# A change to a kernel

A Trainium2 kernel in Tile. Each change is traced through the code before it is run; then its result is given, and at the end why.

## The inputs

From the reference program:

~~~python
D_MODEL = 1024
BATCH = 1
SEQ = 2048
DEPTH = 1
DEC_BATCH = 8
DEC_SEQ = 1
PAST_LEN = 8192
PAGE_SIZE = 128
HEAD_DIM = 64
MIX_WIDTH = D_MODEL
A_HEADS = MIX_WIDTH // 2 // HEAD_DIM
B_HEADS = MIX_WIDTH // 2 // HEAD_DIM
B_KV_HEADS = 2
B_GROUP = B_HEADS // B_KV_HEADS
DILATED_CONFIGS = ((128, 1), (512, 4), (2048, 16))
BAND = 128
A_WINDOW = 2048
B_WINDOW = 128
ROT_DIM = HEAD_DIM // 4
ROPE_THETA = 500000.0
ALPHA = (2 * DEPTH) ** 0.25
BETA = (8 * DEPTH) ** -0.25
LN_EPS = 1e-5
A_W = A_HEADS * HEAD_DIM
B_W = B_HEADS * HEAD_DIM
B_KV_W = B_KV_HEADS * HEAD_DIM
IN_SPLITS = (A_W, A_W, A_W, A_W, B_W, B_KV_W, B_KV_W, B_W)
IN_WIDTH = sum(IN_SPLITS)
SPLIT_IDX = tuple(int(c) for c in np.cumsum(IN_SPLITS)[:-1])
kernel_name = "hymba_dilated_swa_sink_deepnorm_step"
_drawn_inputs = setup_inputs
def setup_inputs(seed: int = 0) -> dict:
    key = jax.random.key(seed)
    ks = jax.random.split(key, 9)
    buf_a = min(A_WINDOW, PAST_LEN)
    buf_b = min(B_WINDOW, PAST_LEN)
    x_prompt = jax.random.normal(ks[0], (BATCH, SEQ, D_MODEL), jnp.float32)
    x_sample = jax.random.normal(ks[1], (DEC_BATCH, DEC_SEQ, D_MODEL), jnp.float32)
    cache_a_kv = jax.random.normal(ks[2], (DEPTH, DEC_BATCH, buf_a, 2, A_HEADS, HEAD_DIM), jnp.float32)
    cache_b_kv = jax.random.normal(ks[3], (DEPTH, DEC_BATCH, buf_b, 2, B_KV_HEADS, HEAD_DIM), jnp.float32)
    w_in = jax.random.normal(ks[4], (DEPTH, D_MODEL, IN_WIDTH), jnp.float32) * D_MODEL ** -0.5
    attn_sinks = 0.5 * jax.random.normal(ks[5], (DEPTH, B_HEADS), jnp.float32)
    w_o = jax.random.normal(ks[6], (DEPTH, MIX_WIDTH, D_MODEL), jnp.float32) * (MIX_WIDTH ** -0.5 * BETA)
    ln_g = 1.0 + 0.05 * jax.random.normal(ks[7], (DEPTH, D_MODEL), jnp.float32)
    ln_b = 0.05 * jax.random.normal(ks[8], (DEPTH, D_MODEL), jnp.float32)
    return {"x_prompt": x_prompt, "x_sample": x_sample, "cache_a_kv": cache_a_kv, "cache_b_kv": cache_b_kv,
            "w_in": w_in, "attn_sinks": attn_sinks, "w_o": w_o, "ln_g": ln_g, "ln_b": ln_b}
def setup_inputs(seed=0):
    import zlib
    import numpy as np
    out = dict(_drawn_inputs(seed))
    spreads = {}
    factors = {'cache_a_kv': 2.667, 'attn_sinks': 200.0, 'cache_b_kv': 5.086}
    for name, (base, spread) in spreads.items():
        noise = np.random.default_rng([zlib.crc32(name.encode()), seed]).standard_normal(out[name].shape)
        drawn = base * np.exp(spread * noise) if base else spread * noise
        out[name] = __import__('jax').numpy.asarray(drawn.astype(out[name].dtype))
    for name, factor in factors.items():
        out[name] = (out[name] * factor).astype(out[name].dtype)
    return out
~~~

## The kernel

This version passes the check below. Parts that the changes do not touch are left out, as marked.

~~~python
from contextlib import ExitStack
from itertools import count
import numpy as np
import concourse.bass as bass
import concourse.tile as tile
from concourse import mybir
from concourse._compat import with_exitstack
F32 = mybir.dt.float32
F32R = mybir.dt.float32r
AF = mybir.ActivationFunctionType
OP = mybir.AluOpType
AX = mybir.AxisListType
D = 1024
SEQ = 2048
NS = 8
TOK = SEQ + NS
CHUNKS = [(0, 384), (384, 384), (768, 384), (1152, 384), (1536, 256), (1792, 264)]
# ... lines 18 to 24 left out
TILES = ["K0", "K1", "QX0", "QX1", "QB0", "QB1", "QB2", "KA0", "KA1", "KA2",
         "QA0", "QA1", "QA2"] + ["G%d" % i for i in range(8)]
KT = ["KA0", "KA1", "KA2", "K0", "K1"]
CHAINS = {1: 16, 4: 4, 16: 1}
RATE_A, RATE_B = 4600, 4600
LEAD = 12000
# ... lines 31 to 36 stand in the diff
    return bass.AP(tensor=t.tensor, offset=t.offset + off, ap=[list(a) for a in ap])
@with_exitstack
def hymba_step(ctx, tc, xt, xs, xr, wq, wv, wo, tab, msk, ident, diag, sinks, lng, lnb,
               kca, vca, kcb, vcb, y, kto, vo):
# ... lines 41 to 46 stand in the diff
    dr = ctx.enter_context(tc.tile_pool(name="dr", bufs=1, space=bass.MemoryType.DRAM))
    qb = dr.tile([64, 8, TOK], F32, name="qb")
    qa = dr.tile([64, 8, TOK], F32, name="qa")
    ks = dr.tile([64, 10, TOK], F32, name="ks")
    vs = dr.tile([5, SEQ, 128], F32, name="vs")
    gs = dr.tile([8, 128, SEQ], F32, name="gs")
# ... lines 53 to 58 stand in the diff
    mixS = const.tile([128, 8, 32], F32, name="mixS")
    G.memset(mixS, 0.0)
    snk = const.tile([128, 8], F32, name="snk")
    slot, due = [0], []
    class Later:
        def __init__(self, fn, steps):
            self.fn, self.at = fn, slot[0] + steps
            due.append(self)
        def run(self):
            if self.fn:
                fn, self.fn = self.fn, None
                fn()
# ... lines 71 to 77 left out
    def soon(fn, steps=1):
        return Later(fn, steps) if steady else fn()
    steady = []
    def split(h, l, x, lo):
# ... lines 82 to 95 stand in the diff
                V.tensor_copy(h[:, k0:k0 + 4], w)
                G.tensor_sub(l[:, k0:k0 + 4], w, h[:, k0:k0 + 4].bitcast(F32))
# ... lines 98 to 103 stand in the diff
            xh, xl = x(kt)
            for a, b in ((w[0], xh), (w[0], xl), (w[1], xh)):
                T.matmul(p[:, :n], a[:, kt, :], b, start=k == 0, stop=k == 23)
                k += 1
    def in_quarters(p, n, terms):
        per = len(terms) // 4
        for i in range(per):
            for e in range(len(terms[0])):
                for j in range(4):
                    a, b = terms[j * per + i][e]
# ... lines 114 to 127 stand in the diff
            S.activation(t[:, :n], src, AF.Copy)
            src = t[:, :n]
        soon(lambda: store(src, name, c0, n))
    def emit_k(pool, width, src, name, c0, n, copy=True):
        if copy:
            t = pool.tile([128, width], F32, name="kf", tag="ra")
            S.activation(t[:, :n], src, AF.Copy)
            src = t[:, :n]
        dma(kto[KT.index(name), :, c0:c0 + n], src)
        store(src, name, c0, n)
    def store(w, name, c0, n):
        for r0, r1, head, dim, per in rows_of(name):
            nh = (r1 - r0) // per
# ... lines 141 to 147 stand in the diff
    xscope = ExitStack()
    xp = xscope.enter_context(tc.tile_pool(name="xp", bufs=1, side="right"))
    wv1 = xscope.enter_context(tc.tile_pool(name="wv1", bufs=1))
    def load_wv(pool, stage, gi, ks=8):
        h = pool.tile([128, 8, VG[gi][1]], F32R, name="wvh")
        l = pool.tile([128, 8, VG[gi][1]], F32R, name="wvl")
        part_wv(stage, gi, h, l, range(ks))
# ... lines 155 to 157 left out
        for k0 in ks:
# ... lines 159 to 162 left out
    with tc.tile_pool(name="wp", bufs=2) as wp, tc.tile_pool(name="pw", bufs=2) as pw:
        X = [[kept.tile([128, 8, n], F32R, name="x%s4" % a, tag="w%d" % i) if ci == 4 else xp.tile([128, 8, n], F32R, name="x%s%d" % (a, ci))
              for i, a in enumerate("hl")] for ci, (_, n) in reversed(list(enumerate(CHUNKS[:5])))][::-1]
        X5 = [[kept.tile([128, 2, XC], F32R, name="x%s5" % a, tag="p%s%d" % (a, k)) for a in "hl"] for k in range(4)]
        def x_of(ci, kt):
            return [t[:, kt % 2] for t in X5[kt // 2]] if ci == 5 else [t[:, kt] for t in X[ci]]
        def load_x(ci, steps=(0, 2, 4, 6, 8)):
            c0, n = CHUNKS[ci]
            for k0, k1 in zip(steps, steps[1:]):
                t = pw.tile([128, 2, NC], F32, name="xin", bufs=4)[:, :k1 - k0]
# ... lines 173 to 176 left out
        def load_w(i, between=None):
            h = wp.tile([128, 8, 128], F32R, name="wh")
            l = wp.tile([128, 8, 128], F32R, name="wl")
            for k0 in range(0, 8, 4):
                w = wp.tile([128, 4, 128], F32, name="w", bufs=2)
                dma(w, wq[i][:, k0:k0 + 4])
                V.tensor_copy(h[:, k0:k0 + 4], w)
                (V if between else G).tensor_sub(l[:, k0:k0 + 4], w, h[:, k0:k0 + 4].bitcast(F32))
# ... lines 185 to 190 stand in the diff
            products(p, W[i], lambda kt: [t[:, :n] for t in x_of(ci, kt)], n)
            return p[:, :n]
        def rope(i, ci, isk):
            c0, n = CHUNKS[ci]
            ct = pw.tile([128, 2, NC], F32, name="ct")
            dma(ct[:, :, :n], tab[1 if isk else 0][:, :, c0:c0 + n])
# ... lines 197 to 200 left out
            a = pw.tile([128, NC], F32, name="ra")
            b = pw.tile([128, NC], F32, name="rb")
            c = pw.tile([128, NC], F32, name="rc")
            d = pw.tile([128, NC], F32, name="rd")
# ... lines 205 to 220 left out
        dma(idt, ident)
        dma(snk, dram(sinks, 0, [[0, 128], [1, 8]]))
        for oi, i in enumerate(order):
# ... lines 224 to 230 stand in the diff
                            dma(xd[a, :, :, x0:x0 + xn], X[ci][a].bitcast(F32))
# ... lines 232 to 237 stand in the diff
                if i == order[-1] and ci == 2:
                    wv_first = load_wv(wv1, pw, 0)
                if i < 4:
                    rope(i, ci, i == 0)
                else:
                    p = project(i, ci, ("mm", "s", "pt", "o")[ci % 4])
                    EMIT[TILES[i][0]](pw, NC, p, TILES[i], c0, n)
    def sample(nm, sp, sk):
        A = nm == "a"
        w, nb, wv_ = (385, 3, 512) if A else (129, 1, 128)
        quarters = [slice(32 * j, 32 * j + 32) for j in range(4)]
# ... lines 249 to 251 left out
        for src, n in ((qa if A else qb, 4), (ks, 4 if A else 1)):
            f = sp.tile([128, n, NS], F32, name="newf", bufs=2)
            for a in range(2):
                r = slice(64 * a, 64 * a + 64)
                if A:
                    dma(f[r], src[:, 0 if src is qa else 2:].rearrange("d (p a) t -> a d p t", a=2)[a, :, :, SEQ:TOK])
                else:
                    dma(f[r], src[:, n * a:n * a + n, SEQ:TOK])
# ... lines 260 to 265 stand in the diff
            for a in range(2):
                r, ns = slice(64 * a, 64 * a + 64), slice(4 * t, 4 * t + 4)
                o = z[r, ns, :, 8 * t + a] if A else z[r, ns, 8 * t + 4 * a:8 * t + 4 * a + 4]
                G.tensor_scalar(o, q[r, :, ns].rearrange("p i n -> p n i"), -0.125, None, op0=OP.mult)
        if A:
            z = z.rearrange("p n i c -> p n (i c)")
# ... lines 272 to 289 stand in the diff
        V.tensor_reduce(m[:, 0:1], p[:, :w], axis=AX.X, op=OP.min)
        if not A:
            V.tensor_scalar(m[:, 1:2], snc, -1.0, None, op0=OP.mult)
            V.tensor_tensor(m[:, 0:1], m[:, 0:1], m[:, 1:2], op=OP.min)
        S.activation(pe, p[:, :w], AF.Exp, scale=-1.0, bias=m[:, 0:1], accum_out=m[:, 2:3])
        if A:
            V.scalar_tensor_tensor(m[:, 3:4], pe[:, w - 1:w], 2.0, m[:, 2:3], op0=OP.mult, op1=OP.add)
# ... lines 297 to 304 left out
        pt = ps.tile([128, 512], F32, name="spt", tag="mm")
        for j in range(nb):
            T.transpose(pt[:, j * 128:j * 128 + 128], pe[:, j * 128:j * 128 + 128], idt)
        th = sp.tile([128, nb, 128], F32, name="th")
        S.activation(th, pt[:, :nb * 128].rearrange("p (a b) -> p a b", b=128), AF.Copy)
        while A and not turned:
# ... lines 311 to 317 stand in the diff
            for pi in range(nb):
                if A:
# ... lines 320 to 332 stand in the diff
            V.tensor_mul(o3, o.rearrange("p (g d) -> p g d", d=64), own[:, t, :, None].to_broadcast([128, g, 64]))
            V.tensor_reduce(od[:, t], os.rearrange("p (g d) -> p d g", d=64), axis=AX.X, op=OP.add)
        while A and len(fresh) < 2:
            yield "wait"
        vx = od[:, 2]
        V.memset(vx, 0.0)
        for n in range(NS):
# ... lines 340 to 345 stand in the diff
        T.transpose(pt[:64, :128], vx, idt)
        pv = pt[:64, :128].rearrange("p (j t i a) -> p a i t j", j=4, t=4, a=2)
        for a in range(2):
            o = mixS[64 * a:64 * a + 64, (0 if A else 4):(4 if A else 8), :8].rearrange("p i (t j) -> p i t j", t=2)
            for t in range(2):
                V.tensor_copy(o[:, :, t], pv[:, a, :, t])
    with xscope, tc.tile_pool(name="spa", bufs=1, reuse_waits="tile") as sp, \
            tc.tile_pool(name="ska", bufs=1, reuse_waits="tile") as sk, \
            tc.tile_pool(name="wv2", bufs=1, reuse_waits="tile") as wv2, \
            tc.tile_pool(name="pv", bufs=2, reuse_waits="tile") as pw:
# ... lines 356 to 361 left out
        for gi, (h0, w) in enumerate(VG):
            wvh, wvl = wvp[gi]
            for tb in VO[gi]:
# ... lines 365 to 381 left out
                for kt in () if new else range(8):
                    ci = max(i for i in range(6) if CHUNKS[i][0] <= tb * 128)
# ... lines 384 to 411 left out
        for _ in news:
            pass
    early.close()
    late = ctx.enter_context(ExitStack())
    ps = late.enter_context(tc.tile_pool(name="ps2", bufs=2, space=bass.MemoryType.PSUM, reuse_waits="tile"))
    wscope = ctx.enter_context(ExitStack())
    kp = ctx.enter_context(tc.tile_pool(name="kp", bufs=2, reuse_waits="tile"))
    ot = ctx.enter_context(tc.tile_pool(name="ot", bufs=1, reuse_waits="tile"))
    ascope = ctx.enter_context(ExitStack())
    at = ascope.enter_context(tc.tile_pool(name="at", bufs=2, reuse_waits="tile"))
    mk = at.tile([128, 3, 256], F32, name="mk", bufs=1)
    def stream(passes):
        with tc.tile_pool(name="gw", bufs=1, side="right", reuse_waits="tile") as gw, \
                tc.tile_pool(name="gx", bufs=2, side="right", reuse_waits="tile") as gx, \
                tc.tile_pool(name="go", bufs=2, side="right", reuse_waits="tile") as go, ExitStack() as fourth:
            g4 = fourth.enter_context(tc.tile_pool(name="g4", bufs=1, side="right", reuse_waits="tile"))
            news = None
            place = count(4)
# ... lines 430 to 447 stand in the diff
            for i in (2, 3):
                weights(i, passes[0][i])
            for pi, names in enumerate(passes):
                more = passes[pi + 1] if pi + 1 < len(passes) else []
                if not more:
                    fourth.close()
                    sp = fourth.enter_context(tc.tile_pool(name="spb", bufs=1, side="right", reuse_waits="tile"))
                    sk = fourth.enter_context(tc.tile_pool(name="skb", bufs=1, side="right", reuse_waits="tile"))
                    news = sample("b", sp, sk)
                route = list(range(8))[::1 if pi % 2 else -1]
                for c, c2 in zip(route, route[1:] + [None]):
                    c0 = 256 * c
                    n = TOK - c0 if c == 7 else 256
                    x, nxt = nxt, []
                    for i, name in enumerate(names):
# ... lines 463 to 470 stand in the diff
                                T.matmul(p[:, :n], a[:, kt, :], b[:, kt % 2, :n], start=kt + e == 0, stop=kt == 7 and e == 2)
                                yield n / 2.4
                        EMIT[name[0]](go, XC, p[:, :n], name, c0, n)
                        if name[0] == "Q":
                            queries.append(name)
                        if news:
                            next(news, None)
# ... lines 478 to 484 stand in the diff
            for _ in news:
                pass
    queries, wo_parts = [], {}
    turn = count()
    ready, merged, resident, rest, first = [], [], [], [], {}
    class Mixed:
        def __init__(self, pool, tb, kts, z, bufs, hbufs, here=None):
            self.kts, self.here, self.cols = kts, here, slice(tb * 128, tb * 128 + 128)
            nk = len(kts)
            self.i = next(turn) % 2 if z == "e" else 0
            self.tile = lambda a, d, n: (
                kept.tile([128, 4, 128], d, name="m" + a, tag="p%s%d" % ("hl"["hltg".index(a) % 2], "hltg".index(a) // 2 * 2 + self.i))
                if z == "e" else pool.tile([128, nk, 128], d, name="m" + a + z, bufs=n))[:, :nk]
            self.hbufs = hbufs
            self.g = self.tile("g", F32, bufs)
            dma(self.g, gs[kts[0]:kts[-1] + 1, :, self.cols].rearrange("k p t -> p k t"))
            self.t = self.tile("t", F32, bufs)
            if here is None:
                dma(self.t, ms[kts[0]:kts[-1] + 1, :, self.cols].rearrange("k p t -> p k t"))
        def parts(self):
            h, l = [self.tile(a, F32R, self.hbufs) for a in "hl"]
# ... lines 506 to 516 left out
        for kt in m:
# ... lines 518 to 530 left out
    def norm(pool, gb, mv, x, R, tb, after=None):
# ... lines 532 to 539 left out
        if tb in PT:
# ... lines 541 to 548 left out
        dma(y[tb * 128:tb * 128 + R], x[:R])
    def load_wo(pool, stage, kt, *more):
        wo_parts[kt] = Parts(pool, stage, wo[:, kt].rearrange("p (a b) -> p a b", b=128), "wo%d" % kt, *more)
    def late_wo(kt):
        pool, tag, bufs = {4: (ot, "oT2", 1), 5: (kp, "v", 2), 6: (kp, "k", 2), 7: (kp, "q", 2)}[kt]
        t = pool.tile([128, 2, 8, 128], F32R, name="wl%d" % kt, tag=tag, bufs=bufs)
        load_wo(None, at, kt, "F", (t[:, 0], t[:, 1]), 2)
# ... lines 556 to 562 stand in the diff
        oe = wscope.enter_context(tc.tile_pool(name="oe", bufs=1, side="right", reuse_waits="tile"))
        ahead = lambda tb: Mixed(None, tb, range(3 if len(ready) < 4 else 4), "e", 0, 0)
        far = ahead(0)
# ... lines 566 to 568 left out
        nxt = near.parts()
        near = far
        for tb in range(16):
# ... lines 572 to 574 left out
            if tb < 15:
                nxt = near.parts()
            near = far
            x = oe.tile([128, D], F32, name="xe", bufs=3)
            dma(x, xr[tb * 128:tb * 128 + 128])
            for nh in range(2):
                p = ps.tile([128, 512], F32, name="po", tag="mm", bufs=2)
# ... lines 582 to 588 stand in the diff
        for tb in range(2):
            m = Mixed(None, tb, rest[tb], "e", 0, 0)
            dma(xx[:, tb], zs[tb * 128:tb * 128 + 128])
            yield None
            yield None
            first[tb] = xx[:, tb], m.parts()
    MI = {16: 0, 4: 1, 1: 2}
    PB, PA = (1,), (16, 4, 1)
    class Job:
        def __init__(self, of, d, si, last, vals):
            self.of, self.d, self.si, self.last, self.vals = of, d, si, last, vals
            self.P, self.T, self.Q = {}, {}, {}
        def fetch_v(self):
# ... lines 602 to 619 stand in the diff
            q = self.of.q
            if self.d == 16:
                self.Q[g] = q[:, g * 512:g * 512 + 512]
                return
            o = at.tile([128, 512], F32, name="qo", bufs=2)
# ... lines 625 to 653 left out
                sm = at.tile([128, 256], F32, name="sm", bufs=3)
# ... lines 655 to 665 left out
        def turn(self, g, bi):
            bank = self.banks(g)[bi]
            k = sum(len(ns) for _, ns in bank)
            pt = ps.tile([128, 2, k, 128], F32, name="ps_pt", tag="pt", bufs=1)
            for h in range(2):
                j = 0
                for c, ns in bank:
                    for n in ns:
# ... lines 674 to 680 stand in the diff
                V.tensor_copy(t, pt)
            self.T[g, bi] = t
        def values(self, g):
            o = ps.tile([128, 512], F32, name="ps_o", tag="o", bufs=1)
            v = self.vals[0]
            begun = [False, False]
            for bi, bank in enumerate(self.banks(g)):
# ... lines 688 to 699 left out
        def evacuate(self, g):
            o = self.ob
            if self.d not in self.of.o:
                self.of.o[self.d] = ot.tile([128, SEQ], F32, name="oT%d" % self.si, bufs=2 if self.si < 2 else 1)
            dst = self.of.o[self.d]
            if self.d == 16:
                S.activation(dst[:, g * 512:g * 512 + 512], o, AF.Copy)
            elif self.d == 4:
# ... lines 708 to 734 stand in the diff
        def __init__(self, pair, isb):
            pats = PB if isb else PA
            self.pair, self.isb = pair, isb
            self.jobs = [Job(self, d, i, i == len(pats) - 1, vb if isb else []) for i, d in enumerate(pats)]
        def begin(self):
            n = len(self.jobs)
            self.st = at.tile([128, 3, 2, 2, 16], F32, name="st")
            self.o = {}
            self.sd = dr2.tile([2, n, 2, SEQ], F32, name="sd%d" % n)
            self.fd = dr2.tile([2, n, SEQ], F32, name="fd%d" % n)
    def statistics(job):
        pst = ps.tile([128, 512], F32, name="pst", tag="pt", bufs=1)
        T.transpose(pst[:64, :128], job.of.st[:, job.si].rearrange("p a b c -> p (a b c)"), idt)
        stT = at.tile([64, 128], F32, name="stT")
        V.tensor_copy(stT, pst[:64, :128])
        yield
# ... lines 751 to 764 stand in the diff
        mn = at.tile([128, 2, 16], F32, name="mn", bufs=1)
        w = at.tile([128, 2, 2, 16], F32, name="wts", bufs=1)
        dn = at.tile([128, 2, 16], F32, name="dn", bufs=1)
        V.scalar_tensor_tensor(mn, sk, -1.0, m, op0=OP.mult, op1=OP.min)
        V.tensor_sub(w[:, 0], mn, m)
        V.tensor_add(w[:, 1], mn, sk)
        S.activation(w, w, AF.Exp)
        yield
        V.tensor_mul(dn, w[:, 0], den)
        V.tensor_add(dn, dn, w[:, 1])
        V.reciprocal(dn, dn)
        V.scalar_tensor_tensor(w[:, 0], w[:, 0], 0.5, dn, op0=OP.mult, op1=OP.mult)
        yield
        pst = ps.tile([128, 512], F32, name="pst", tag="pt", bufs=1)
        T.transpose(pst[:32, :128], w[:, 0].rearrange("p a b -> p (a b)"), idt)
        stT = at.tile([64, 128], F32, name="stT")
# ... lines 781 to 787 stand in the diff
        fd = job.of.fd
        kt, o = 4 + job.of.pair, job.of.o[1]
        F = ot.tile([128, SEQ], F32, name="F1", tag="oT1", bufs=2)
        for c in range(0, 4, 4 if kt < 7 else 1):
            wide = 512 if kt == 7 else SEQ
            for a in range(2):
                dma(F[a * 64:a * 64 + 64, c * 512:c * 512 + wide],
                    dram(fd, a * SEQ + c * 512, [[0, 64], [1, wide]]))
        yield
        yield
        for c in range(4):
            cc = slice(c * 512, c * 512 + 512)
# ... lines 800 to 812 stand in the diff
        dn = at.tile([128, 2, 16], F32, name="dn", bufs=1)
        w = at.tile([128, 2, 3, 16], F32, name="wts", bufs=1)
        wd = at.tile([128, 2, 16], F32, name="wd", bufs=1)
        V.tensor_tensor(mn, sc[:, :, 0, 0], sc[:, :, 1, 0], op=OP.min)
        V.tensor_tensor(mn, mn, sc[:, :, 2, 0], op=OP.min)
        for pi in range(3):
            V.tensor_sub(w[:, :, pi], mn, sc[:, :, pi, 0])
        S.activation(w, w, AF.Exp)
        yield
        V.tensor_mul(dn, w[:, :, 0], sc[:, :, 0, 1])
        for pi in range(1, 3):
            V.tensor_mul(wd, w[:, :, pi], sc[:, :, pi, 1])
            V.tensor_add(dn, dn, wd)
        V.reciprocal(dn, dn)
# ... lines 827 to 833 stand in the diff
        Fs = []
        def fetch(c):
            F = at.tile([128, 3, 256], F32, name="F", bufs=2)
            for a in range(2):
                dma(F[a * 64:a * 64 + 64],
# ... lines 839 to 860 stand in the diff
        yield from out_early()
    follow = others()
    next(follow)
    debt = 0.0
    def advance(ns):
        nonlocal debt
        debt += ns
        while debt > 0:
            t = next(follow, None)
            if t is None:
                debt = 0.0
                break
            debt -= t
    pairs = [Pair(p, isb) for isb in (False, True) for p in range(4)]
    jobs = [j for p in pairs for j in p.jobs]
    starts = [4 * jobs.index(p.jobs[0]) for p in pairs]
    N = 4 * len(jobs)
    loads = {}
    for before, p in zip(pairs, pairs[1:]):
# ... lines 880 to 912 stand in the diff
            if new:
                if i in starts:
                    new.of.begin()
                new.scores(i % 4)
            if old:
                old.values((i - 2) % 4)
            if new:
                new.weights(i % 4, range(3))
# ... lines 921 to 927 stand in the diff
            for sl in range(4):
                if mid and sl * nb % 4 == 0:
                    mid.turn((i - 1) % 4, sl * nb // 4)
                if new and sl < 2:
                    new.weights(i % 4, ((3, 4, 5), (6, 7))[sl])
                if sl == 2 and i + 1 < N:
                    jobs[(i + 1) // 4].fetch_q((i + 1) % 4)
                if mid:
                    advance((RATE_B if i > starts[4] else RATE_A) / 4)
# ... lines 937 to 943 stand in the diff
    ascope.close()
    for _ in follow:
        pass
    late.close()
    ps = ctx.enter_context(tc.tile_pool(name="ps3", bufs=2, space=bass.MemoryType.PSUM, reuse_waits="tile"))
    with tc.tile_pool(name="ol", bufs=1, reuse_waits="tile") as ol:
# ... lines 950 to 954 left out
        late = None
        for i, tb in enumerate([16] + list(range(16))):
            if tb == 16:
                V.tensor_mul(mixS[:, :, :NS], mixS[:, :, :NS], sgS)
            R = 8 if tb == 16 else 128
# ... lines 960 to 990 left out
            late = (ol, gb, mv, x, R, tb)
        norm(*late)
def rows_of(name):
# ... lines 994 to 1000 left out
    head = {"QB": 0, "QA": 8, "KA": 2}[name[:2]]
    return [(0, 128, head, 16 + 16 * t, 16)]
def _constants():
# ... lines 1004 to 1014 left out
    msk = np.zeros((128, 3, 256), np.float32)
# ... lines 1016 to 1025 left out
def _own():
    r = np.arange(128)
    own = np.zeros((128, 20), np.float32)
    for t in range(2):
        at = r[r % 32 // 8 == t]
# ... lines 1031 to 1033 left out
def kernel(**inputs):
# ... lines 1035 to 1050 left out
        for r0, r1, head, dim, per in rows_of(name):
# ... lines 1052 to 1059 left out
    wq = np.stack([w[:, c].reshape(8, 128, 128).transpose(1, 0, 2) for c in cols])
    vc = np.concatenate([np.arange(128) + off["vB"], np.arange(512) + off["vA"]])
    wv = w[:, vc].reshape(8, 128, 640).transpose(1, 0, 2)
    wo = f["w_o"][0].reshape(8, 128, D).transpose(1, 0, 2)
    tab, msk = _constants()
# ... lines 1065 to 1067 left out
    kca = ka.reshape(NS, 384, 4, 128).transpose(0, 3, 2, 1)
    vca = ca[:, rows, 1].reshape(NS, 3, 128, 512)
    kcb = cb[:, :, 0].reshape(NS, 128, 128).transpose(2, 0, 1)
    vcb = cb[:, :, 1].reshape(NS, 128, 128).transpose(1, 0, 2)
# ... lines 1072 to 1082 left out
    for name, a in ins.items():
        a = np.ascontiguousarray(a)
        arrays["in_" + name] = a
        args.append(nc.dram_tensor("in_" + name, a.shape, mybir.dt.from_np(a.dtype), kind="ExternalInput").ap())
    for name, shape in (("y", (TOK, D)), ("kto", (5, 128, TOK)), ("vo", (TOK, 640))):
        args.append(nc.dram_tensor("out_" + name, shape, F32, kind="ExternalOutput").ap())
# ... lines 1089 to 1091 left out
    yy, kt, vv = r["out_y"], r["out_kto"], r["out_vo"]
# ... lines 1093 to 1098 left out
        for r0, r1, head, dim, per in rows_of(name):
            nh = (r1 - r0) // per
            kh[head:head + nh, dim:dim + per] = kt[j, r0:r1].reshape(per, nh, TOK).transpose(1, 0, 2)
    kt = kh
    kp = kt[:, :, :SEQ].transpose(2, 0, 1)[inv]
# ... lines 1104 to 1111 left out
~~~

## The check

Each version is built for the chip and then run in the instruction-level simulator with its race detector on. The run must end, and the outputs must be finite and agree with the reference within bounds. A version can fail by a data race, a semaphore race, a deadlock, NaN or inf, wrong values, a read of memory that it has not written, or a refusal by the build. The simulator fills memory that was never written with NaN and refuses most reads of bytes that still belong to an earlier tile. Tile gives a tile its slot at its first write; tiles of one tag take their slots in the order in which the code first writes them, while other ready work may be reordered; a deadlock over slots is found when the kernel is built.

## Change 1, to the kernel above

~~~diff
--- before.py
+++ after.py
@@ -31,6 +31,7 @@
 ENGINES = [getattr(mybir.EngineType, e) for e in ("PE", "Activation", "DVE", "Pool", "SP")]
 VG = [(0, 384), (384, 256)]
 VO = [[*range(6), 16, *range(6, 16)], [12, 13, *range(6), 16, *range(6, 12), 14, 15]]
+READY = ["QB2", "G0", "G1", "G2", "G3", "G4", "G5", "G6", "G7", 0, 1, 2, 3]
 FIRST = ["QB0", "QB1", "QB2", "G0"]
 PT = (1, 4, 7, 10, 13)
 def dram(t, off, ap):
@@ -41,6 +42,7 @@
     nc = tc.nc
     V, S, G, T = nc.vector, nc.scalar, nc.gpsimd, nc.tensor
     dma = nc.sync.dma_start
+    put = nc.scalar.dma_start
     const = ctx.enter_context(tc.tile_pool(name="const", bufs=1))
     early = ctx.enter_context(ExitStack())
     ps = early.enter_context(tc.tile_pool(name="ps", bufs=2, space=bass.MemoryType.PSUM))
@@ -53,6 +55,7 @@
     ms = dr.tile([8, 128, SEQ], F32, name="ms")
     zs = dr.tile([SEQ, D], F32, name="zs")
     xd = dr.tile([2, 128, 8, TOK], F32, name="xd")
+    wd = dr.tile([len(READY), 2, 128, 8, 128], F32, name="wd")
     idt = const.tile([128, 128], F32, name="idt")
     sgS = const.tile([128, 8, NS], F32, name="sgS")
     vsd = dr.tile([NS, 640], F32, name="vsd")
@@ -82,14 +85,14 @@
         S.activation(h, x, AF.Copy)
         lo.tensor_sub(l, x, h.bitcast(F32))
     class Parts:
-        def __init__(self, pool, stage, src, name, tag="wst", both=None, bufs=4):
+        def __init__(self, pool, stage, src, name, tag="wst", both=None, bufs=2):
             self.hl = both or [pool.tile([128, 8, 128], F32R, name=name + a) for a in "hl"]
             ws = []
             for k0 in range(0, 8, 4):
                 w = stage.tile([128, 4, 128], F32, name="wst", tag=tag, bufs=bufs)
                 dma(w, src[:, k0:k0 + 4])
                 ws.append(w)
-            self.late = Later(lambda: self.make(ws), 2)
+            self.late = Later(lambda: self.make(ws), 5)
         def make(self, ws):
             h, l = self.hl
             for k0, w in zip((0, 4), ws):
@@ -98,6 +101,10 @@
         def __iter__(self):
             self.late.run()
             return iter(self.hl)
+    def ready_parts(which, both):
+        for a, t in enumerate(both):
+            dma(t.bitcast(F32), wd[READY.index(which), a])
+        return both
     def products(p, w, x, n):
         k = 0
         for kt in range(8):
@@ -114,14 +121,14 @@
                     T.matmul(p[32 * j:32 * j + 32, :n], a, b, start=i + e == 0, stop=i == per - 1 and e == len(terms[0]) - 1)
     def emit_gate(pool, width, p, name, c0, n):
         gi = int(name[1:])
-        th = pool.tile([128, width], F32, name="th", tag="ra")
+        th = pool.tile([128, width], F32, name="th", tag="ra", bufs=3 if steady else 2)
         S.activation(th[:, :n], p, AF.Tanh, scale=0.5)
         sg = th
         V.scalar_tensor_tensor(sg[:, :n], th[:, :n], 1.0, p, op0=OP.add, op1=OP.mult)
         m = min(n, SEQ - c0)
         if m < n:
             G.tensor_copy(sgS[:, gi, :], sg[:, m:n])
-        soon(lambda: dma(gs[gi, :, c0:c0 + m], sg[:, :m]))
+        soon(lambda: (put if steady else dma)(gs[gi, :, c0:c0 + m], sg[:, :m]))
     def emit_q(pool, width, src, name, c0, n, copy=True):
         if copy:
             t = pool.tile([128, width], F32, name="qf", tag="qf")
@@ -141,7 +148,7 @@
             t = ks if name[0] == "K" else qa if head >= 8 else qb
             if name[0] == "Q":
                 head %= 8
-            dma(t[dim:dim + per, head:head + nh, c0:c0 + n], w[r0:r1])
+            (put if steady else dma)(t[dim:dim + per, head:head + nh, c0:c0 + n], w[r0:r1])
     EMIT = {"K": emit_k, "Q": emit_q, "G": emit_gate}
     keep = ctx.enter_context(ExitStack())
     kept = keep.enter_context(tc.tile_pool(name="kept", bufs=1, side="right", reuse_waits="tile"))
@@ -185,6 +192,15 @@
                 if between and k0 == 0:
                     between()
             W[i] = (h, l)
+        def make_ready(j):
+            e, k0 = READY[j // 2], j % 2 * 4
+            src = wo[:, e].rearrange("p (a b) -> p a b", b=128) if isinstance(e, int) else wq[TILES.index(e)]
+            w, h, l = [pw.tile([128, 4, 128], t, name="rd" + a, tag="xin", bufs=4) for a, t in (("w", F32), ("h", F32R), ("l", F32R))]
+            dma(w, src[:, k0:k0 + 4])
+            V.tensor_copy(h, w)
+            G.tensor_sub(l, w, h.bitcast(F32))
+            for a, t in enumerate((h, l)):
+                dma(wd[j // 2, a, :, k0:k0 + 4], t.bitcast(F32))
         def project(i, ci, tag):
             n = CHUNKS[ci][1]
             p = ps.tile([128, 512], F32, name="p" + tag, tag=tag)
@@ -224,7 +240,8 @@
             for ci in range(6):
                 if oi == 0 and ci < 5:
                     load_x(ci + 1)
-                if oi == 1:
+                n_ = 6 * oi + ci
+                if 12 <= n_ < 18:
                     x0, xn = CHUNKS[ci]
                     for a in range(2):
                         if ci < 5:
@@ -232,6 +249,8 @@
                         else:
                             for k in range(4):
                                 dma(xd[a, :, 2 * k:2 * k + 2, x0:x0 + xn], X5[k][a].bitcast(F32))
+                if 18 <= n_ < 18 + 2 * len(READY):
+                    make_ready(n_ - 18)
                 if ci == (2 if i < 4 else 1) and oi + 1 < len(order):
                     load_for(order[oi + 1])
                 c0, n = CHUNKS[ci]
@@ -260,6 +279,9 @@
             yield
             parts.append(f)
         q, kself = parts
+        if not A:
+            yield
+            yield
         z = sp.tile([128, NS, 4, 34] if A else [128, NS, 32], F32, name="z")
         G.memset(z, 0.0)
         for t in range(2):
@@ -272,18 +294,28 @@
         else:
             snc = sp.tile([128, 1], F32, name="snc")
             dma(snc, dram(sinks, 0, [[0, 16], [1, 8], [1, 1]]))
-        p = ps.tile([128, 512], F32, name="sc" + nm, tag="mm") if A else None
+            kcs = []
+            for t in range(2):
+                kc = sk.tile([128, 4, w], F32, name="kc", tag="cache", bufs=2)
+                dma(kc[:, :, :w - 1], kcb[:, 4 * t:4 * t + 4])
+                kcs.append(kc)
+            yield
+            yield
+            for t, kc in enumerate(kcs):
+                V.tensor_copy(kc[:, :, w - 1], kself[:, 0, 4 * t:4 * t + 4])
+            yield
+        p = ps.tile([128, 512], F32, name="sc" + nm, tag="mm")
         for t in range(2):
             for i in range(4 if A else 1):
+                if not A:
+                    for j, c in enumerate(quarters):
+                        T.matmul(p[c, :w], z[:, 4 * t + j], kcs[t][:, j], start=t == 0, stop=t == 1)
+                    continue
                 kc = sk.tile([128, 4, w], F32, name="kc", tag="cache", bufs=2)
-                dma(kc[:, :, :w - 1], kca[4 * t:4 * t + 4, :, i].rearrange("n p c -> p n c") if A else kcb[:, 4 * t:4 * t + 4])
+                dma(kc[:, :, :w - 1], kca[4 * t:4 * t + 4, :, i].rearrange("n p c -> p n c"))
                 V.tensor_copy(kc[:, :, w - 1], kself[:, i, 4 * t:4 * t + 4])
-                if not A:
-                    yield
-                p = p or ps.tile([128, 512], F32, name="sc" + nm, tag="mm")
                 for j, c in enumerate(quarters):
-                    T.matmul(p[c, :w], z[:, 4 * t + j, 32 * i:32 * i + 32], kc[:, j], start=t + i == 0,
-                             stop=t == 1 and i == (3 if A else 0))
+                    T.matmul(p[c, :w], z[:, 4 * t + j, 32 * i:32 * i + 32], kc[:, j], start=t + i == 0, stop=t == 1 and i == 3)
                 yield
         pe = sp.tile([128, w], F32, name="spe")
         m = sp.tile([128, 8], F32, name="m")
@@ -311,7 +343,14 @@
             yield "wait"
         yield
         od = sp.tile([128, 3, 64], F32, name="od")
-        oa = None
+        if not A:
+            vcs = []
+            for t in range(2):
+                vc = sk.tile([128, 4, w], F32, name="vc", tag="cache", bufs=2)[:, :, :128]
+                dma(vc, vcb[:, 4 * t:4 * t + 4])
+                vcs.append(vc)
+            yield
+            yield
         for t in range(2):
             if A or t == 0:
                 oa = ps.tile([128, 512], F32, name="so" + nm, tag="mm")
@@ -320,13 +359,12 @@
                     vc = wv1.tile([128, 4, 512], F32, name="vc", tag=("wvh", "wvl")[(3 * t + pi) % 2])
                     dma(vc, vca[4 * t:4 * t + 4, pi].rearrange("n p c -> p n c"))
                 else:
-                    vc = sk.tile([128, 4, w], F32, name="vc", tag="cache", bufs=2)[:, :, :128]
-                    dma(vc, vcb[:, 4 * t:4 * t + 4])
-                    yield
+                    vc = vcs[t]
                 o = oa[:, :512] if A else oa[:, 128 * t:128 * t + 128]
                 for j, c in enumerate(quarters):
                     T.matmul(o[c], th[:, pi, c], vc[:, j], start=pi == 0 and (A or t == 0), stop=pi == nb - 1, skip_group_check=True)
-                yield
+                if A:
+                    yield
             os = sp.tile([128, wv_], F32, name="os", bufs=1)
             o3 = os.rearrange("p (g d) -> p g d", d=64)
             g = wv_ // 64
@@ -340,6 +378,9 @@
             r = 32 * (n % 4) + 8 * (n // 4)
             dma(vx[r:r + 8], dram(vsd, n * 640 + (128 if A else 0), [[64, 8], [1, 64]] if A else [[64, 2], [0, 4], [1, 64]]))
         yield
+        if not A:
+            yield
+            yield
         V.scalar_tensor_tensor(vx, vx, pe[:, w - 1:w], od[:, 0], op0=OP.mult, op1=OP.add)
         V.tensor_add(vx, vx, od[:, 1])
         pt = ps.tile([128, 512], F32, name="spo", tag="mm")
@@ -430,18 +471,18 @@
             def piece(c, k0):
                 c0 = 256 * c
                 n = TOK - c0 if c == 7 else 256
-                i = next(place) % 6
+                i = next(place) % 8
                 hl = [(kept if i < 4 else gx).tile([128, 2, XC], F32R, name="gx" + a, tag="p%s%d" % (a, i), bufs=1) for a in "hl"]
                 for a, t in enumerate(hl):
                     dma(t[:, :, :n].bitcast(F32), xd[a, :, 2 * k0:2 * k0 + 2, c0:c0 + n])
                 return hl
             def weights(i, name):
-                src = wq[TILES.index(name)]
                 if i < 2:
                     t = kept.tile([128, 2, 8, 128], F32R, name="gw%d" % i, tag="w%d" % i)
-                    ws[name] = Parts(None, gx, src, "", both=(t[:, 0], t[:, 1]))
+                    hl = t[:, 0], t[:, 1]
                 else:
-                    ws[name] = Parts(gw if i < 3 else g4, gx, src, "gw%d" % i)
+                    hl = [(gw if i < 3 else g4).tile([128, 8, 128], F32R, name="gw%d%s" % (i, a)) for a in "hl"]
+                ws[name] = ready_parts(name, hl)
             ws = dict(zip(passes[0], resident_w))
             nxt = X5
             yield 0
@@ -463,8 +504,7 @@
                         p = ps.tile([128, 512], F32, name="pg", tag="mm", bufs=2)
                         wh, wl = ws[name]
                         for kt in range(8):
-                            if c2 is not None and kt % 2 == 0 and (
-                                    i * 4 + kt // 2 < 2 or (i == len(names) - 1 and len(nxt) < 4 and kt > 0)):
+                            if c2 is not None and kt % 2 == 0 and i == 0:
                                 nxt.append(piece(c2, len(nxt)))
                             xh, xl = x[kt // 2]
                             for e, (a, b) in enumerate(((wh, xh), (wh, xl), (wl, xh))):
@@ -478,7 +518,7 @@
                         if c2 is None:
                             if not more and i < 2:
                                 t = kept.tile([128, 2, 8, 128], F32R, name="wo%d" % i, tag="w%d" % i)
-                                load_wo(None, gx, i, "wst", (t[:, 0], t[:, 1]))
+                                wo_parts[i] = ready_parts(i, (t[:, 0], t[:, 1]))
                             for e in range(i, len(more) if name == names[-1] else min(i + 1, len(more))):
                                 weights(e, more[e])
                 nxt = x
@@ -556,7 +596,7 @@
     def out_early():
         wO = wscope.enter_context(tc.tile_pool(name="wO", bufs=1, side="right", reuse_waits="tile"))
         for kt in (2, 3):
-            load_wo(wO, wO, kt, "wst")
+            wo_parts[kt] = ready_parts(kt, [wO.tile([128, 8, 128], F32R, name="wo%d%s" % (kt, a)) for a in "hl"])
             yield 100
         while len(ready) < 3:
             yield None
@@ -582,7 +622,7 @@
                 yield from out_products(p, m, nh, True, True)
                 xx = x[:, nh * 512:nh * 512 + 512]
                 V.scalar_tensor_tensor(xx, xx, ALPHA, p, op0=OP.mult, op1=OP.add)
-            soon(lambda x=x, tb=tb: dma(zs[tb * 128:tb * 128 + 128], x))
+            soon(lambda x=x, tb=tb: put(zs[tb * 128:tb * 128 + 128], x))
         while len(merged) < 3:
             yield None
         xx = ot.tile([128, 2, D], F32, name="x0", tag="oT1", bufs=2)
@@ -602,18 +642,24 @@
             if self.vals:
                 return
             v = kp.tile([128, 16, 128], F32, name="v")
+            self.vals.append(v)
             src = vs[0 if self.of.isb else 1 + self.of.pair]
             if self.d == 16:
-                dma(v, src.rearrange("(p r) c -> p r c", r=16))
+                s16 = src.rearrange("(p r) c -> p r c", r=16)
+                for j in range(4):
+                    dma(v[:, 4 * j:4 * j + 4], s16[:, 4 * j:4 * j + 4])
+                    yield
             elif self.d == 4:
                 s4 = src.rearrange("(b i j r) c -> j i b (r c)", b=4, i=32, j=4)
                 for j in range(4):
                     dma(v[32 * j:32 * j + 32].rearrange("p (b r) c -> p b (r c)", b=4), s4[j])
+                    yield
             else:
                 s1 = src.rearrange("(b i r) c -> i r b c", b=16, i=8)
                 for i in range(8):
                     dma(v[i::8], s1[i])
-            self.vals.append(v)
+                    if i % 2:
+                        yield
         def two(self, n):
             return n % CHAINS[self.d] != 0
         def fetch_q(self, g):
@@ -674,7 +720,7 @@
                         a = 128 if self.two(n) and n == c else 0
                         T.transpose(pt[:, h, j], self.P[h, n][:, a:a + 128], idt)
                         j += 1
-            t = at.tile([128, 2, k, 128], F32, name="pT", bufs=5)
+            t = at.tile([128, 2, k, 128], F32, name="pT", bufs=4)
             if bi % 4 == 3:
                 S.activation(t, pt, AF.Copy)
             else:
@@ -708,27 +754,35 @@
                 S.activation(dst.rearrange("p (j r b i) -> p r b j i", j=4, r=4, b=4)[:, g], o.rearrange("p (b j i) -> p b j i", b=4, j=4), AF.Copy)
             else:
                 S.activation(dst.rearrange("p (r b e i) -> p b e r i", r=16, b=4, e=4)[:, g], o.rearrange("p (e r i) -> p e r i", e=4, r=16), AF.Copy)
-    def load_k(pair, isb):
-        k = kp.tile([128, SEQ], F32, name="k")
-        for h in range(2):
-            dma(k[64 * h:64 * h + 64], ks[:, pair // 2 if isb else 2 + 2 * pair + h, :SEQ])
-        return k
-    def load_q(pair, isb):
-        q = kp.tile([128, SEQ], F32, name="q")
-        for h in range(2):
-            dma(q[64 * h:64 * h + 64], (qb if isb else qa)[:, 2 * pair + h, :SEQ])
-        return q
+    def load_k(p):
+        p.k = kp.tile([128, SEQ], F32, name="k")
+        for c in range(2):
+            for h in range(2):
+                cc = slice(1024 * c, 1024 * c + 1024)
+                dma(p.k[64 * h:64 * h + 64, cc], ks[:, p.pair // 2 if p.isb else 2 + 2 * p.pair + h, cc])
+            yield
+    def load_q(p):
+        p.q = kp.tile([128, SEQ], F32, name="q")
+        for c in range(2):
+            for h in range(2):
+                cc = slice(1024 * c, 1024 * c + 1024)
+                dma(p.q[64 * h:64 * h + 64, cc], (qb if p.isb else qa)[:, 2 * p.pair + h, cc])
+            yield
     def load_first():
-        k = kp.tile([128, SEQ], F32, name="k")
-        q = kp.tile([128, SEQ], F32, name="q")
+        k = pairs[0].k = kp.tile([128, SEQ], F32, name="k")
+        q = pairs[0].q = kp.tile([128, SEQ], F32, name="q")
         v = kp.tile([128, 16, 128], F32, name="v")
+        jobs[0].vals.append(v)
         for g in range(4):
             c = slice(512 * g, 512 * g + 512)
             for t, src, h0 in ((k, ks, 2), (q, qa, 0)):
                 for h in range(2):
                     dma(t[64 * h:64 * h + 64, c], src[:, h0 + h, c])
+            if g == 0:
+                dma(mk, msk)
+                yield
             dma(v[:, 4 * g:4 * g + 4], vs[1].rearrange("(p r) c -> p r c", r=16)[:, 4 * g:4 * g + 4])
-        return k, q, v
+            yield
     dr2 = ctx.enter_context(tc.tile_pool(name="dr2", bufs=2, space=bass.MemoryType.DRAM))
     vb = []
     class Pair:
@@ -751,14 +805,14 @@
         for h in range(2):
             sd = job.of.sd[h, job.si]
             if job.d == 16:
-                dma(sd.rearrange("k (n p) -> (k n) p", n=16), stT[32 * h:32 * h + 32])
+                put(sd.rearrange("k (n p) -> (k n) p", n=16), stT[32 * h:32 * h + 32])
                 continue
             for kind in range(2):
                 src = stT[32 * h + 16 * kind:32 * h + 16 * kind + 16]
                 if job.d == 4:
-                    dma(sd[kind].rearrange("(j n i) -> n j i", j=4, n=16), src.rearrange("n (j i) -> n j i", j=4))
+                    put(sd[kind].rearrange("(j n i) -> n j i", j=4, n=16), src.rearrange("n (j i) -> n j i", j=4))
                 else:
-                    dma(sd[kind].rearrange("(r b i) -> b r i", r=16, b=16), src.rearrange("n (r i) -> n r i", r=16))
+                    put(sd[kind].rearrange("(r b i) -> b r i", r=16, b=16), src.rearrange("n (r i) -> n r i", r=16))
     def merge_b(job):
         m, den = job.of.st[:, 0, :, 0], job.of.st[:, 0, :, 1]
         sk = snk[:, 2 * job.of.pair:2 * job.of.pair + 2, None].to_broadcast([128, 2, 16])
@@ -781,7 +835,7 @@
         V.tensor_copy(stT[:32], pst[:32, :128])
         yield
         for h in range(2):
-            dma(job.of.fd[h, 0].rearrange("(r b i) -> b r i", r=16, b=16),
+            put(job.of.fd[h, 0].rearrange("(r b i) -> b r i", r=16, b=16),
                 stT[16 * h:16 * h + 16].rearrange("n (r i) -> n r i", r=16))
         yield
         yield
@@ -800,13 +854,14 @@
             (G if c % 2 else V).tensor_mul(o[:, cc], o[:, cc], F[:, cc])
             yield
             if kt < 7:
-                dma(ms[kt, :, cc], o[:, cc])
+                put(ms[kt, :, cc], o[:, cc])
         merged.append(kt)
         resident.append(o)
     def merge_a(job):
         fd, oT = job.of.fd, job.of.o
         sc = at.tile([128, 2, 3, 2, 16], F32, name="sc", bufs=1)
         dma(sc.rearrange("p a b c e -> p (a b c) e"), job.of.sd.rearrange("a b c (p e) -> p (a b c) e", e=16))
+        yield
         yield
         yield
         mn = at.tile([128, 2, 16], F32, name="mn", bufs=1)
@@ -827,7 +882,7 @@
         for pi in range(3):
             V.scalar_tensor_tensor(w[:, :, pi], w[:, :, pi], 0.5, dn, op0=OP.mult, op1=OP.mult)
         yield
-        dma(fd.rearrange("a c (p e) -> p (a c) e", e=16), w.rearrange("p a c e -> p (a c) e"))
+        put(fd.rearrange("a c (p e) -> p (a c) e", e=16), w.rearrange("p a c e -> p (a c) e"))
         yield
         yield
         kt = job.of.pair
@@ -839,22 +894,25 @@
                     dram(fd, a * 3 * SEQ + c * 256, [[0, 64], [SEQ, 3], [1, 256]]))
             Fs.append(F)
         fetch(0)
-        yield
         fetch(1)
+        yield
         yield
         for c in range(8):
             cc = slice(c * 256, c * 256 + 256)
             F = Fs[c]
+            E = V if kt == 3 and c % 2 else G
             m = at.tile([128, 256], F32, name="mx")
-            G.tensor_mul(m, oT[PA[0]][:, cc], F[:, 0])
+            E.tensor_mul(m, oT[PA[0]][:, cc], F[:, 0])
             for pi, d in enumerate(PA[1:]):
                 t = at.tile([128, 256], F32, name="mxt", bufs=1)
-                G.tensor_mul(t, oT[d][:, cc], F[:, 1 + pi])
-                G.tensor_add(m, m, t)
-            yield
+                E.tensor_mul(t, oT[d][:, cc], F[:, 1 + pi])
+                E.tensor_add(m, m, t)
+            yield
+            if kt < 3:
+                yield
             if c < 6:
                 fetch(c + 2)
-            dma(ms[kt, :, cc], m)
+            put(ms[kt, :, cc], m)
         ready.append(kt)
     def others():
         yield from stream([FIRST, ["G1", "G2", "G3", "G4"], ["G5", "G6", "G7"]])
@@ -880,33 +938,35 @@
         s0 = starts[pairs.index(before)]
         loads[s0 + (1 if before.isb else 5)] = p, "k"
         loads[s0 + (2 if before.isb else 8)] = p, "q"
-    spare = {starts[6]: 4, starts[5] + 6: 5, starts[6] + 1: 6, starts[6] + 3: 7}
-    chains = []
+    spare = {starts[5] + 3: 4, starts[5] + 6: 5, starts[6] + 1: 6, starts[6] + 3: 7}
+    chains, ends, fetches = [], [], []
     def step():
         tick()
-        if chains and next(chains[0], 1):
-            chains.pop(0)
+        for todo in (chains, ends, fetches):
+            while todo and next(todo[0], 1):
+                todo.pop(0)
     def prefetch(i):
         p, what = loads.get(i, (None, None))
         if what == "k":
-            p.k = pairs[pairs.index(p) - 1].k if p.isb and p.pair % 2 else load_k(p.pair, p.isb)
+            if p.isb and p.pair % 2:
+                p.k = pairs[pairs.index(p) - 1].k
+            else:
+                fetches.append(load_k(p))
         elif what == "q":
             while p.isb and len(queries) < 24:
                 next(follow)
-            p.q = load_q(p.pair, p.isb)
+            fetches.append(load_q(p))
         if i % 4 == 2 and i // 4 + 1 < len(jobs):
-            jobs[i // 4 + 1].fetch_v()
+            fetches.append(jobs[i // 4 + 1].fetch_v())
         if i in spare:
             late_wo(spare[i])
     with tc.manual_schedule(engines=set(ENGINES)):
         steady.append(True)
-        pairs[0].k, pairs[0].q, v = load_first()
-        jobs[0].vals.append(v)
-        dma(mk, msk)
-        V.tensor_scalar(mk, mk, -1.0, None, op0=OP.mult)
-        for _ in range(4):
-            advance(LEAD / 4)
+        for n, _ in enumerate(load_first()):
+            advance(LEAD / 5)
             step()
+            if n == 1:
+                V.tensor_scalar(mk, mk, -1.0, None, op0=OP.mult)
         jobs[0].fetch_q(0)
         for i in range(N + 2):
             new, mid, old = [jobs[k // 4] if 0 <= k < N else None for k in (i, i - 1, i - 2)]
@@ -921,7 +981,7 @@
             if old:
                 old.evacuate((i - 2) % 4)
                 if (i - 2) % 4 == 3 and old.last:
-                    chains.append(merge_b(old) if old.of.isb else merge_a(old))
+                    (ends if old.of.isb else chains).append(merge_b(old) if old.of.isb else merge_a(old))
             if new:
                 prefetch(i)
             nb = len(mid.banks(0)) if mid else 0
@@ -937,7 +997,7 @@
                 step()
             if mid and (i - 1) % 4 == 3 and not mid.of.isb:
                 chains.append(statistics(mid))
-        while chains:
+        while chains or ends or fetches:
             step()
         tick(True)
         steady.clear()
~~~

### Trace

1. The diff, in order.
- READY: 13 names. `put`: DMAs issued from ACT. DRAM tile `wd`.
- Parts: `bufs` 4 to 2, `Later` 2 to 5 steps. `ready_parts` reads `wd`.
- emit_gate: tag "ra" 3 slots when steady. Gate and Q stores use `put` when steady.
- make_ready: tag "xin", writes `wd`. `xd` stores move to n_ 12..17.
- sample "b": kc and vc loaded ahead, tag "cache" with 2 slots, more yields.
- piece: `% 8`. weights and wo 0..3 come from `wd`.
- fetch_v, load_k, load_q, load_first become generators.
- pT: 5 to 4 slots.
- merge_a spacing and engine; `spare` moves; lists `ends` and `fetches`.

2. make_ready indices. The stream takes 11 of 21 tiles, so `order` covers the other 10, in 8 entries, and n_ runs 0..47. `18 <= n_ < 18 + 2 * len(READY)` covers 18..43, so j is 0..25: entries 0..12, both halves k0 = 0 and 4. Every byte of `wd` is written before the stream. Names asked for are QB2 and G0 (pass 0), G1..G7, then 0..3, all in READY; QB0 and QB1 come from `resident_w`. Each "xin" tile is 4*128*4 = 2048 bytes against 2*384*4 = 3072 for `t`. h and l are written by V and G and read by two DMAs, in tile-tracked memory.

3. Does the `wd` in merge_a hide the DRAM tile? `wd = at.tile([128, 2, 16]...)` is local to merge_a. `ready_parts` and make_ready close over the outer one. No clash.

4. ready_parts return value. A tuple or list of two unpacks in `wh, wl = ws[name]`, as Parts did by `__iter__`. The body of out_products is left out.

5. Pieces. `place = count(4)`. The first chunk reads X5 in kept 0..3 and its `i == 0` loop, kt = 0, 2, 4, 6, writes gx 4..7. The second reads 4..7 and writes 0..3, whose readers were issued a chunk earlier. A pass makes 28 pieces; pass 1 starts with x in 4..7 and counter 32, slot 0. Pass 2 starts with x in 0..3 and counter 60, slot 4. No piece lands on the set being read. Space in gx: 8 tiles of 2*264*4 = 16896 bytes if XC is 264, against 4 such plus 4 wst = 16640; go gains about 1 KiB and `at` loses a pT slot of at least 2 KiB if k is 2 or more. Little growth.

6. sample "b". Both kc tiles sit in the two "cache" slots; V fills column w-1; the matmuls of both t read them. The vc tiles are allocated afterwards. Scores: `start=t == 0, stop=t == 1` per quadrant c, and the Trainium skill's PSUM page makes bits per bank and quadrant, so the four starts do not disturb each other. For the values, t=1 has no start and writes columns 128..255, whose bits t=0's start cleared: overwrite, as wanted.

7. Generators. A job's fetch_v is queued at i%4==2 and takes 4 steps; each i has 4 steps. values first runs at the next job's start+2. load_k is queued at s0+5 (2 steps), load_q at s0+8, and the next start is s0+12. In B, q is queued at s0+2, finishes in that i, and fetch_q runs at s0+3. load_first yields 5 times, with mk loaded before n=0 and negated after n=1. `jobs` and `pairs` are bound before the call. The v slot reused at 4j+2 had its last reader at 4j+1.

8. pT with 4 slots. At each i, `old.values` precedes `mid.turn`. `sl * nb // 4` gives at most 4 tiles per group, so all older ones have their readers already issued.

9. merge_a, pair 3 (starts 36; B starts 48, 52, 56, 60). Appended at i=49; after statistics it begins at step 1, has its weights by step 5, fetches 0 and 1 at step 8, uses c=0 at step 10 and c=7 at step 17 (i=53, sl=1). Each `fetch(c + 2)` follows the reads of F[c]: two slots suffice. For pairs 0..2, c=7 falls at step 24, i = s0+19; oT2 is rewritten at s0+22. merge_b of the first B pair enters `ends` at i=53, while merge_a last needs "dn" at step 5 and "wts" at step 6 (i=50). Their interleaving shares no live single-slot tile. B1's oT0 tile, written at i=54, takes the slot last read at 53.

10. late_wo. Tag "F" with 2 slots, `make` due 5 steps later. i=55 (kt 4): made in 56, before 57. But 57 (kt 6), 58 (kt 5) and 59 (kt 7) are 4 steps apart. Does kt 5's DMA at i=58 need slots whose readers come later in the code? Yes: kt 6's `make` runs in the first step of 58, after prefetch. The DMA on SP waits for V and G.

11. Is that wait circular? Before that `make`, V and G hold only the first turn, weights and one advance of i=58. The turn needs scores already computed. The advance covers about 1150 ns. In out_early, `dma(x, xr...)` and the V operation that reads x are separated by at least nine 512-column products, about 1.9 us, so not by one advance; `near` was loaded a block earlier; the tail after `merged` yields None twice before parts(). `make` for kt 6 needs only DMAs ahead of the held one and a "k" slot last read at i=55. V and G therefore reach it and SP resumes. The same shape repeats at 59. The engines are separate queues, so no cycle is visible, though the margin is thin. The default `bufs=2` may create a similar hold for `resident_w`, whose creating lines are left out.

12. `put`. For the data of these stores ACT waits for V, G or ACT results already issued, and the DRAM tiles gs, ms, zs, sd, fd and qb keep their tracked dependencies. The Trainium skill's DMA page gives no order between queues, so the later SP reads rest on completion semaphores, which Tile emits for these tiles.

13. The other late_wo targets. oT2 is free from 53 and written in 56; the v slot is free from 49; the "q" slot written in 60 was last read at 59. These close.

14. Weighing. No wrong index or unwritten read appeared. The riskiest access is the "F" reuse at 57..59, a slot deadlock if order were stricter than per engine; `step()`, which runs `tick()` first and reaches `make` without needing the held DMA, closes it. The forecast is a pass, with deadlock as the main alternative.

Verdict before the run: it passes the check (chance of passing: 62 in 100).

### Result

The version passed the check. It also gave the right result on a Trainium2 chip.

## Why change 1 passed

A near version deadlocked:

~~~text
DeadlockException: Deadlock detected!
Tile oT0_11712 (needed by I-11713, InstActivation from kernel.py::756) is waiting for a slot of tag 'oT0' (without tag= or offset=, a tile's tag is its name) of pool 'ot' (bufs=2); all of that tag's slots are held by oT0_11148, oT0_9287.
Tile sm_11763 (needed by I-11764, InstCustomDveAnt from kernel.py::702) is waiting for a slot of tag 'sm' (without tag= or offset=, a tile's tag is its name) of pool 'at' (bufs=3); all of that tag's slots are held by sm_11721, sm_11725, sm_11729.
[cut]
~~~

From that version to this one (the hunks that bear on the fault; 2 others are left out):

~~~diff
--- before.py
+++ after.py
@@ -861,5 +861,4 @@
         fd, oT = job.of.fd, job.of.o
         sc = at.tile([128, 2, 3, 2, 16], F32, name="sc", bufs=1)
-        yield
         dma(sc.rearrange("p a b c e -> p (a b c) e"), job.of.sd.rearrange("a b c (p e) -> p (a b c) e", e=16))
         yield
@@ -887,5 +886,4 @@
         yield
         yield
-        yield
         kt = job.of.pair
         Fs = []
@@ -897,5 +895,4 @@
             Fs.append(F)
         fetch(0)
-        yield
         fetch(1)
         yield
@@ -904,12 +901,14 @@
             cc = slice(c * 256, c * 256 + 256)
             F = Fs[c]
+            E = V if kt == 3 and c % 2 else G
             m = at.tile([128, 256], F32, name="mx")
-            G.tensor_mul(m, oT[PA[0]][:, cc], F[:, 0])
+            E.tensor_mul(m, oT[PA[0]][:, cc], F[:, 0])
             for pi, d in enumerate(PA[1:]):
                 t = at.tile([128, 256], F32, name="mxt", bufs=1)
-                G.tensor_mul(t, oT[d][:, cc], F[:, 1 + pi])
-                G.tensor_add(m, m, t)
-            yield
-            yield
+                E.tensor_mul(t, oT[d][:, cc], F[:, 1 + pi])
+                E.tensor_add(m, m, t)
+            yield
+            if kt < 3:
+                yield
             if c < 6:
                 fetch(c + 2)
@@ -940,10 +939,10 @@
         loads[s0 + (1 if before.isb else 5)] = p, "k"
         loads[s0 + (2 if before.isb else 8)] = p, "q"
-    spare = {starts[6]: 4, starts[5] + 6: 5, starts[6] + 1: 6, starts[6] + 3: 7}
-    chains, fetches = [], []
+    spare = {starts[5] + 3: 4, starts[5] + 6: 5, starts[6] + 1: 6, starts[6] + 3: 7}
+    chains, ends, fetches = [], [], []
     def step():
         tick()
-        for todo in (chains, fetches):
-            if todo and next(todo[0], 1):
+        for todo in (chains, ends, fetches):
+            while todo and next(todo[0], 1):
                 todo.pop(0)
     def prefetch(i):
~~~

Tag `oT0` has two slots, since `bufs=2 if self.si < 2 else 1`. Every pair's first job uses it: d=16 in A, d=1 in B. The second B pair (start 52) first writes its tile at i=54, in the slot of the fourth A pair (start 36). That slot frees only after `merge_a` reads `oT[PA[0]]` for c=7.

Number the steps from 0 at i=49, four per i. In the passing version `merge_a` begins at step 1, reaches c=0 at step 10 and c=7 at step 17, which is i=53, with two steps (18 and 19) left before i=54. The spacing `if kt < 3: yield` keeps the fourth pair at one step per chunk.

In the near version one `next` per step starts `merge_a` at step 2, three more yields precede c=0 (step 14), and two yields per chunk put c=7 at step 28, i=56. The evacuation at i=54, on ACT, is then written before the read that would free its slot, and the `put` DMAs of the later chunks, which free the two `mx` slots, stand behind it on ACT under `manual_schedule`, so GpSimd does not reach that read. The message says so: `oT0_11712`, needed by an Activation, waits on `oT0_11148` and `oT0_9287`, likely the first B pair's and the fourth A pair's tiles. The `sm` wait likely follows from the stall.

The deciding rule comes from the code's `bufs` and the message's slot report.

The trace in hindsight. The forecast was right. Step 9 decided it: its c=7 "at step 17 (i=53, sl=1)" and "written at i=54, takes the slot last read at 53" recount correctly, and the near run fails on that tag.

Step 14 misplaced the risk in "The riskiest access is the "F" reuse at 57..59": the near run's message, as printed, names `oT0` and not `F`, and the passing version clears `oT0` by only two steps.

Step 13 is false in "last read at 59": `fetch_q((i + 1) % 4)` for group 59 runs at i=58, though the copy line itself is left out.

Steps 4 and 11 leaned on the left-out body of `out_products`, and step 11 on the unprinted making of `resident_w`. The pass settles both for the build.

To carry over. When yields are added to a generator that makes the last read of a slotted tile, count its steps up to that read and compare with the loop trip that next writes the slot, above all where the period shortens, as here from 12 trips to 4.
